# Transformer layer: two attention groups, gated mixing, squared-ReLU feed-forward

A Trainium2 kernel in raw Bass, and a series of changes to it. Each change is traced through the code, then its result is given.

Each engine runs its own instruction stream, and counting semaphores order the streams. The sync engine loads weight slabs into four raw buffers; the scalar engine copies each slab into a float32r high part, and GPSIMD or the vector engine subtracts to get the low part, so that the tensor engine can multiply in split precision. Attention runs in 32 steps of two heads by one query tile: scores go to PSUM, the vector engine adds the bias and takes the maximum, and the normalised probabilities are transposed and multiplied with the values, while gate slabs fill the gaps on the tensor engine. The branch and output products then form the residual x1, which is kept feature-major in rows 0 to 7 of `store` and token-major in rows 8 to 15. The feed-forward part squares the ReLU and forms the down product by seven block products, whose scaled sums are added to the residual rows and stored.

## The inputs

The reference program's inputs, by name, type and shape:

~~~text
x: float32 [1, 512, 1024]
rel_bias: float32 [32, 16]
g_mix: float32 [1, 1024]
w_in: float32 [1, 1024, 4352]
b_gate: float32 [1, 2048]
q_norm_a: float32 [1, 64]
k_norm_a: float32 [1, 64]
q_norm_b: float32 [1, 64]
k_norm_b: float32 [1, 64]
sinks: float32 [1, 8]
w_branch_a: float32 [1, 512, 1024]
w_branch_b: float32 [1, 512, 1024]
w_out: float32 [1, 1024, 1024]
g_ffn: float32 [1, 1024]
w_ff1: float32 [1, 1024, 4096]
w_ff2: float32 [1, 4096, 1024]
~~~

## The kernel

This version passes the check below. Parts that the changes do not touch are left out, as marked.

~~~python
import numpy as np
import concourse.bass as bass
from concourse import mybir
from contextlib import ExitStack
D, S, HD, DFF = 1024, 512, 64, 4096
P = 128
KT = D // P
QT = S // P
NBUCKET, MAXDIST, WINDOW = 32, 2048, 128
EPS = 1e-6
MASK = -1e30
NH = 16
N_QKV, N_GATE, N_BRANCH, N_OUT = 18, 16, 8, 8
G_GATE = N_QKV
G_BRANCH = G_GATE + N_GATE
G_OUT = G_BRANCH + N_BRANCH
G_FF = G_OUT + N_OUT
CHUNKS, TILES = 8, 4
N_FF = CHUNKS * TILES
G_DOWN = G_FF + N_FF
N_SLABS = G_DOWN + N_FF
LATE = G_BRANCH + 2
AHEAD = 7
RAW, WS = 4, 2
FIRST = 2
WARM_UP = 10
QKV_KIND = ["k", "q", "q", "v", "q", "v", "q", "v"] + ["k", "q"] * 4 + ["v"] * 2
QKV_TILE = [0, 1, 2, 0, 3, 1, 4, 2] + [5, 9, 6, 10, 7, 11, 8, 12] + [3, 4]
FIRST_A = 8
Y_B, Y_A = 1, 9
C_MIX, C_FFN, C_BGATE, C_NORM, C_SINK, N_PAR = 0, 8, 16, 32, 36, 44
T_A, T_B, N_TAB = 0, 640, 1024
B11, B12, B21, B22 = range(4)
PRODUCTS = 7
X_BANK, Z_BANK, Y_BANK = 0, 2, 4
BANK_OF = [X_BANK, Z_BANK, Y_BANK, X_BANK, Z_BANK, Y_BANK, Z_BANK]
READ_LAST = [3, 6, 5, 0, 1, 2, 4]
OPENS = (0, 1, 2)
SUM_OF = [None, 1, 3, 0, 3, 1, 2]
SLOT = [0, 1, 2, 3, 0, 1, 2]
FREED_BY = [4, 5, 6, 3, 0, 1, 2]
U_ORDER = [0, 4, 1, 2, 3, 5, 6]
T_UNITS, B_UNITS = (1, 2, 4, 6), (0, 3, 5)
STEPS = 4 * NH // 2
def norm_column(slab):
    return C_NORM + (0 if slab < FIRST_A else 2) + (QKV_KIND[slab] == "q")
def build(nc, x_t, slabs, params, table, onehot, tab_dram, out):
    F32, R = mybir.dt.float32, mybir.dt.float32r
    ALU, ACT = mybir.AluOpType, mybir.ActivationFunctionType
    ctx = ExitStack()
    with ctx:
        def sb(name, shape, dt):
            return ctx.enter_context(nc.sbuf_tensor(name, shape, dt))
        def two(name, shape):
            at = nc.sbuf_base
            first = sb(name, shape, R)
            return first, nc.alloc_sbuf_tensor_at(name + "_again", shape, F32, offset=at)
        def sem(name):
            return ctx.enter_context(nc.semaphore(name))
# ... lines 60 to 79 left out
        bank = [ctx.enter_context(nc.psum_tensor(f"bank{i}", [P, 512], F32)) for i in range(8)]
# ... lines 81 to 86 left out
        fix = store[:, 9, :]
        pre = [store[:, 13, :], store[:, 5, :]]
        sq_hi, sq_lo = [pt_hi[:, j, :] for j in (0, 1)], [pt_lo[:, j, :] for j in (0, 2)]
        pre_v = store[:, 10, :]
        tab = bias_m[0:NH, 0:2, :].rearrange("p a n -> p (a n)")
        hot = probs[0:NBUCKET + 1, 0:2, :].rearrange("p a n -> p (a n)")
        tabw = probs[0:NBUCKET + 1, 2, 0:NH]
        tmp_a, tmp_b = probs[:, 0, :], probs[:, 1, :]
        def flat(block):
            return block.rearrange("p a n -> p (a n)")
        v_block = [v_parts[:, j, :, :, :].rearrange("p t a d -> p (t a d)") for j in range(5)]
        raw_b = [flat(bias_m[:, 0:2, :]), flat(bias_m[:, 2:4, :]),
                 flat(qk_hi_again[:, 8:10, :]), flat(qk_hi_again[:, 10:12, :])]
        t_1, t_2 = flat(qk_lo_again[:, 8:10, :]), flat(qk_lo_again[:, 10:12, :])
        unit_from = [raw_b[B11], t_2, t_1, raw_b[B21], raw_b[B12], raw_b[B22], t_2]
        unit_hi = v_block[0:4]
        unit_lo = [v_block[4], flat(pt_hi[:, 0:2, :]), flat(pt_hi[:, 2:4, :]), flat(pt_lo[:, 0:2, :])]
        u_raw = probs
        def u_block(row, part):
            return u_raw[:, row:row + 3:2, S // 2 * part:S // 2 * (part + 1)]
        def halves(tile):
            return tile.rearrange("p (a n) -> p a n", a=2)
        a11, a12, a21, a22 = u_block(0, 0), u_block(1, 0), u_block(0, 1), u_block(1, 1)
        s_2, s_3 = halves(x_lo_again[:, 7, :]), halves(x_hi_again[:, 7, :])
        s_4 = halves(y_both[:, :])
        u_from = [a11, s_2, a21, a12, s_3, s_4, a22]
        sums = [[store[:, 8 + 2 * (m + 2 * (j // 2)) + j % 2, :] for m in range(2)] for j in range(4)]
        common = [pt_lo_again[:, 2 + m, :] for m in range(2)]
        x1_rows = store[:, 8:16, :].rearrange("p (t a) n -> p t (a n)", a=2)
        ms2, r2 = softmax[:, 0, 0:QT], softmax[:, 1, 0:QT]
        arrived = [sem(f"slab_arrived{i}") for i in range(RAW)]
        x_arrived = [sem(f"x_arrived{i}") for i in range(KT)]
        par_arrived = sem("par_arrived")
        tab_arrived = sem("tab_arrived")
        tab_stored = sem("tab_stored")
        bias_arrived = [sem(f"bias_arrived{i}") for i in range(4)]
        out_stored = sem("out_stored")
        const_ready, ident_ready = sem("const_ready"), sem("ident_ready")
        par_ready = sem("par_ready")
        w_hi_ready, w_lo_ready = sem("w_hi_ready"), sem("w_lo_ready")
        slab_done = sem("slab_done")
        acc_read = sem("acc_read")
        x_hi_ready, x_lo_ready = sem("x_hi_ready"), sem("x_lo_ready")
        xsq_ready, xsum_ready = sem("xsq_ready"), sem("xsum_ready")
# ... lines 131 to 140 left out
        vt_done, v_hi_ready, v_lo_ready = sem("vt_done"), sem("v_hi_ready"), sem("v_lo_ready")
        scores_done, max_ready = sem("scores_done"), sem("max_ready")
        sink_ready, exp_ready = sem("sink_ready"), sem("exp_ready")
        rec_ready, probs_ready = sem("rec_ready"), sem("probs_ready")
        pt_done, pt_hi_ready, pt_lo_ready = sem("pt_done"), sem("pt_hi_ready"), sem("pt_lo_ready")
        pv_done, y_part_ready, y_sum_ready = sem("pv_done"), sem("y_part_ready"), sem("y_sum_ready")
        y_hi_ready, y_lo_ready = sem("y_hi_ready"), sem("y_lo_ready")
        gate_ready = sem("gate_ready")
        part_ready, m_ready = sem("part_ready"), sem("m_ready")
        m_hi_ready, m_lo_ready = sem("m_hi_ready"), sem("m_lo_ready")
        x2_arrived = [sem(f"x2_arrived{i}") for i in range(KT)]
        x1_hi_ready, x1_lo_ready = sem("x1_hi_ready"), sem("x1_lo_ready")
        x1t_done, x1_rows_ready = sem("x1t_done"), sem("x1_rows_ready")
        ms2_ready, r2_ready = sem("ms2_ready"), sem("r2_ready")
        relu_ready, u_ready, s_ready = sem("relu_ready"), sem("u_ready"), sem("s_ready")
        u_hi_ready, u_lo_ready = sem("u_hi_ready"), sem("u_lo_ready")
        b_arrived = [sem(f"b_arrived{i}") for i in range(4)]
        t_ready, t_lo_ready, b_lo_ready = sem("t_ready"), sem("t_lo_ready"), sem("b_lo_ready")
        unit_hi_ready = sem("unit_hi_ready")
        product_done, sum_read = sem("product_done"), sem("sum_read")
        rest_sum_ready = sem("rest_sum_ready")
        out_ready = sem("out_ready")
        def qk_count(slab):
            return sum(kind != "v" for kind in QKV_KIND[:slab])
        def v_count(slab):
            return sum(kind == "v" for kind in QKV_KIND[:slab])
        def read(g):
            return g - N_QKV + 1
        def acc(g):
            return bank[(0, 1, 2, 6, 7)[g % 5]]
        def is_v(g):
            return QKV_KIND[g] == "v"
        N_QK, N_V = qk_count(N_QKV), v_count(N_QKV)
        def key_tiles(i, qt):
            return QT - 1 - qt, min(2, qt + 1) if i < 8 else qt + 1
        HEADS = [slice(0, HD), slice(HD, P)]
        def units(step):
            p, qt = step // QT, QT - 1 - step % QT
            return [(2 * step + e, 2 * p + e, e, qt) for e in range(2)]
        def slot(u):
            return (u % 4) ^ 2
        def reversed_tiles(i, qt):
            k0, nk = key_tiles(i, qt)
            return slice(P * k0, P * (k0 + nk))
        def scores_at(i, e, qt):
            at = S // 2 if (qt % 2 == 0 if i < 8 else qt == 0) else 0
            return bank[3 + e][:, at:at + P * key_tiles(i, qt)[1]]
        def score_steps(step):
            if STEPS // 2 <= step and step % QT < 2:
                return (step,)
            return (step, step + 1) if step % 2 == 0 else ()
        def q_tile(i):
            return (1 + i // 2) if i < 8 else (Y_A + i // 2 - 4)
        def k_tile(i):
            return 0 if i < 8 else 5 + i // 2 - 4
        def y_tile(p):
            return (Y_B + p) if p < 4 else (Y_A + p - 4)
        def branch_banks(n):
            return (bank[3], bank[1]) if n % 2 else (bank[0], bank[4])
        def y_bank(e):
            return bank[2] if e else bank[7]
        def y_part(i):
            return store[0:HD, 14 + i % 2, :] if i < NH - 4 else bias_m[0:HD, i % 2, :]
        def unit_count(k, c):
            return c * PRODUCTS + (k + 1)
        def u_count(k, c):
            return c * PRODUCTS + (U_ORDER.index(k) + 1)
        def product_count(k, m, c):
            return c * (2 * PRODUCTS) + (2 * PRODUCTS + 2 * k + m + 1)
        def freed_count(k, c):
            return product_count(FREED_BY[k], 1, c) - (2 * PRODUCTS if FREED_BY[k] >= k else 0)
        def sum_at(k, m):
            return common[m] if k == 0 else sums[SUM_OF[k]][m]
        def tokens(j, m):
            return m + 2 * (j // 2)
        def factor(j, m):
            t = tokens(j, m)
            return r2[:, t:t + 1]
        def load_first(engine, g):
            engine.dma_start(w_raw[:, g, 0:FIRST * P], slabs[g][:, 0:FIRST * P]).then_inc(first_arrived[g], 16)
        def load_rest(engine, g):
            engine.dma_start(w_raw[:, g, FIRST * P:D], slabs[g][:, FIRST * P:D]).then_inc(arrived[g], 16)
        block = ctx.enter_context(nc.Block())
        @block.sync
        def _(sp):
# ... lines 226 to 233 left out
            def load_bias(i):
# ... lines 235 to 239 left out
                src = bass.AP(tensor=tab_dram.tensor, offset=i * N_TAB + at, ap=[[1, P], [1, n]])
                sp.dma_start(bias_m[:, i % 4, 0:n], src).then_inc(bias_arrived[i % 4], 16)
            sp.dma_start(par[:, :], params).then_inc(par_arrived, 16)
            for k in range(KT):
                sp.dma_start(store[:, k, :], x_t[k]).then_inc(x_arrived[k], 16)
            load_first(sp, 1)
            load_rest(sp, 1)
            sp.dma_start(hot, onehot).then_inc(tab_arrived, 16)
            sp.dma_start(tabw[0:NBUCKET, :], table).then_inc(tab_arrived, 16)
            def load_down(b, src):
                sp.dma_start(raw_b[b], src).then_inc(b_arrived[b], 16)
            def slab_of(c, g):
                if isinstance(c, int):
                    return slabs[c * TILES + g]
                at = sp.snap(c * TILES + g)
                return slabs[bass.ds(at, 1)].rearrange("a p n -> (a p) n")
            for g in range(2, G_FF + AHEAD):
# ... lines 257 to 265 left out
                if G_BRANCH + 6 <= g < G_OUT + 6:
                    n = g - G_BRANCH - 6
                    sp.wait_ge(acc_read, read(G_BRANCH + n))
                    sp.dma_start(store[:, n, :], x_t[n]).then_inc(x2_arrived[n], 16)
                if G_OUT + 5 <= g < G_OUT + 9:
                    if g == G_OUT + 5:
                        sp.wait_ge(max_ready, 2 * STEPS)
                        sp.wait_ge(slab_done, G_OUT)
                    b = (B11, B12, B22, B21)[g - G_OUT - 5]
                    load_down(b, slabs[G_DOWN + b])
                load_slab(g)
            def load_up(j, c):
                src = slab_of(c, G_FF + j)
                sp.wait_ge(w_lo_ready, c * TILES + (G_FF + j - RAW))
                sp.dma_start(w_raw[:, (G_FF + j) % RAW, :], src).then_inc(arrived[(G_FF + j) % RAW], 16)
            def reload(b, k, c):
                src = slab_of(c, G_DOWN + TILES + b)
                sp.wait_ge(product_done, product_count(k, 1, c))
                load_down(b, src)
# ... lines 285 to 294 left out
            for n, (j, m) in enumerate((j, m) for j in (0, 3, 1, 2) for m in range(2)):
                sp.wait_ge(out_ready, n + 1)
                sp.dma_start(out[tokens(j, m)][:, S * (j % 2):S * (j % 2 + 1)], sums[j][m]).then_inc(out_stored, 16)
            sp.wait_ge(out_stored, 16 * 8)
        @block.gpsimd
# ... lines 300 to 304 left out
            def split_lo(g, count, lots=1):
                pool.wait_ge(w_hi_ready, count)
                pool.tensor_tensor(w_lo[:, g % WS, :], w_raw[:, g % RAW, :],
                                   w_hi[:, g % WS, :].bitcast(F32), ALU.subtract).then_inc(w_lo_ready, lots)
            def qk_split_lo(g):
                t, n = QKV_TILE[g], qk_count(g)
                pool.wait_ge(qk_hi_ready, n + 1)
                pool.tensor_tensor(qk_lo[:, t, :], pre[n % 2], qk_hi[:, t, :].bitcast(F32),
                                   ALU.subtract).then_inc(qk_lo_ready, 1)
            def normalise(step):
                for u, i, e, qt in units(step):
                    n = P * key_tiles(i, qt)[1]
                    pool.wait_ge(rec_ready, step + 1)
                    pool.tensor_scalar(probs[:, u % 4, 0:n], probs[:, u % 4, 0:n], rec[:, u % 8:u % 8 + 1], 1.0,
                                       ALU.mult, ALU.mult).then_inc(probs_ready, 1)
            def y_lo(p):
                pool.wait_ge(y_hi_ready, p + 1)
                pool.tensor_tensor(qk_lo[:, y_tile(p), :], y_both[:, :], qk_hi[:, y_tile(p), :].bitcast(F32),
                                   ALU.subtract).then_inc(y_lo_ready, 1)
# ... lines 324 to 340 left out
            def up_lo(j, c):
                split_lo(G_FF + j, c * TILES + (G_FF + j + 3))
            def down_lo(k, c):
                pool.wait_ge(unit_hi_ready, unit_count(k, c))
                pool.tensor_tensor(unit_lo[SLOT[k]], unit_from[k], unit_hi[SLOT[k]].bitcast(F32),
                                   ALU.subtract).then_inc(b_lo_ready, 1)
# ... lines 347 to 357 left out
        def _(act):
            def split_hi(g, c=0):
                act.wait_ge(arrived[g % RAW], 16 * (g // RAW + 1) + c * (16 * TILES // RAW))
                if g >= WS:
                    act.wait_ge(slab_done, c * TILES + (g - WS + 1))
                act.activation(w_hi[:, g % WS, :], w_raw[:, g % RAW, :], ACT.Copy).then_inc(w_hi_ready, 1)
            def hi_part(g, part, loaded):
                act.wait_ge(loaded, 16)
                act.activation(w_hi[:, g, part], w_raw[:, g, part], ACT.Copy).then_inc(w_hi_ready, 1)
# ... lines 367 to 380 left out
            for k in range(KT):
                if k == 3:
                    split_hi(2)
                if k > 4:
                    act.wait_ge(xsum_ready, k - 4)
                act.activation(xsq[k % 4] if k else x_sum, store[:, k, :], ACT.Square).then_inc(xsq_ready, 1)
            def qkv_square(g):
                n = qk_count(g)
# ... lines 389 to 393 left out
            def power(out_, square, in_, ready, count):
                act.activation(out_, in_, ACT.Ln).then_inc(ready, 1)
                act.wait_ge(ready, count - 2)
                act.activation(out_, out_, ACT.Exp, scale=-0.5).then_inc(ready, 1)
                act.wait_ge(ready, count - 1)
                act.activation(square, out_, ACT.Square).then_inc(ready, 1)
            def qkv_hi(g):
                n, t = qk_count(g), QKV_TILE[g]
                act.wait_ge(pre_ready, n + 1)
                act.activation(qk_hi[:, t, :], pre[n % 2], ACT.Copy).then_inc(qk_hi_ready, 1)
            def v_hi(g):
                act.wait_ge(vt_done, v_count(g) + 1)
                act.activation(v_parts[:, QKV_TILE[g], :, 0::2, :],
                               bank[5][:, :].rearrange("p (t e d) -> p t e d", t=QT, e=2),
                               ACT.Copy).then_inc(v_hi_ready, 1)
# ... lines 409 to 449 left out
            def probs_t_hi(step):
                for u, i, e, qt in units(step):
                    keys = reversed_tiles(i, qt)
                    act.wait_ge(pt_done, u + 1)
                    act.activation(pt_hi[:, slot(u), keys], bank[5 + e][:, keys], ACT.Copy).then_inc(pt_hi_ready, 1)
            def gate(n):
                for j in (n, 8 + n):
                    act.wait_ge(acc_read, read(G_GATE + j))
                    act.activation(store[:, j, :], store[:, j, :], ACT.Sigmoid,
                                   bias=par[:, C_BGATE + j:C_BGATE + j + 1]).then_inc(gate_ready, 1)
# ... lines 460 to 465 left out
            def y_hi(p):
                act.wait_ge(y_sum_ready, 2 * p + 2)
                act.activation(qk_hi[:, y_tile(p), :], y_both[:, :], ACT.Copy).then_inc(y_hi_ready, 1)
# ... lines 469 to 493 left out
            def x1_rows_copy(n):
                act.wait_ge(x1t_done, n + 1)
                act.activation(x1_rows[:, :, P * n:P * n + P], bank[n % 5][:, :].rearrange("p (t n) -> p t n", t=QT),
                               ACT.Copy).then_inc(x1_rows_ready, 1)
            for n in range(N_OUT):
                act.wait_ge(acc_read, read(G_OUT + n))
                act.activation(qk_hi[:, n, :], store[:, n, :], ACT.Copy,
                               scale=par[:, C_FFN + n:C_FFN + n + 1]).then_inc(x1_hi_ready, 1)
# ... lines 502 to 504 left out
            def relu(j, c):
                act.wait_ge(slab_done, c * TILES + (G_FF + j + 1))
                act.activation(u_raw[:, j % TILES, :], bank[7 - j % 2][:, :], ACT.Relu).then_inc(relu_ready, 1)
            def square(j, c):
                act.wait_ge(relu_ready, c * TILES + (j + 1))
                u = u_raw[:, j % TILES, :]
                act.activation(u, u, ACT.Square).then_inc(u_ready, 1)
# ... lines 512 to 524 left out
            def mean_squares(t):
                act.activation(flat(store[:, 2 * t:2 * t + 2, :]), x1_rows[:, t, :], ACT.Square,
                               accum_out=ms2[:, t:t + 1]).then_inc(ms2_ready, 1)
            def chunk(c, first=False, last=False):
# ... lines 529 to 534 left out
                if first:
                    act.wait_ge(x1_rows_ready, KT)
                    mean_squares(0)
                    mean_squares(1)
# ... lines 539 to 571 left out
        def _(dve):
# ... lines 573 to 580 left out
            for a in (1, 3):
                col = par[:, C_NORM + a:C_NORM + a + 1]
                dve.tensor_scalar(col, col, HD ** -0.5, None, ALU.mult).then_inc(par_ready, 1)
            sinks = par[:, C_SINK:C_SINK + 8]
            dve.tensor_scalar(sinks, sinks, -1.0, None, ALU.mult).then_inc(par_ready, 1)
            def split_first(g):
                part = slice(0, FIRST * P)
                dve.wait_ge(w_hi_ready, 2 * g + 1)
                dve.tensor_tensor(w_lo[:, g, part], w_raw[:, g, part], w_hi[:, g, part].bitcast(F32),
                                  ALU.subtract).then_inc(first_ready, 1)
            def split_rest(g):
                part = slice(FIRST * P, D)
                dve.wait_ge(w_hi_ready, 2 * g + 2)
                dve.tensor_tensor(w_lo[:, g, part], w_raw[:, g, part], w_hi[:, g, part].bitcast(F32),
                                  ALU.subtract).then_inc(rest_ready, 1)
# ... lines 596 to 625 left out
            def x_mean_square():
                dve.wait_ge(ms_done, 1)
                dve.tensor_scalar(r_inv_sq, bank[5][:, :], EPS, None, ALU.add).then_inc(ms_ready, 1)
                dve.wait_ge(ms_ready, 1)
            def qk_mean(g):
# ... lines 631 to 650 left out
            def v_scale(g):
# ... lines 652 to 654 left out
                if n:
                    dve.wait_ge(vt_done, n)
                dve.tensor_tensor(pre_v[:, ::-1], acc(g)[:, :], r_all[:, :], ALU.mult).then_inc(pre_v_ready, 1)
            def v_split_lo(g):
                t = QKV_TILE[g]
                dve.wait_ge(v_hi_ready, v_count(g) + 1)
                dve.tensor_tensor(v_parts[:, t, :, 1::2, :],
                                  bank[5][:, :].rearrange("p (t e d) -> p t e d", t=QT, e=2),
                                  v_parts[:, t, :, 0::2, :].bitcast(F32),
                                  ALU.subtract).then_inc(v_lo_ready, 1)
            def table_half(h):
                dve.wait_ge(tab_done, h + 1)
                dve.tensor_copy(tab[:, S * h:S * h + S], bank[5][0:NH, :]).then_inc(tab_copied, 1)
# ... lines 668 to 671 left out
            qk_mean(1)
            for g in range(2, N_QKV):
                if g in (10, 11):
                    table_half(g - 10)
                if not is_v(g):
                    qk_split_squares(g)
                else:
                    v_scale(g)
                if g == 2:
                    dve.wait_ge(r_root_ready, 3)
                    refine(r_all[:, :], r_root, r_root_sq, r_inv_sq, r_ready, 2)
                    qk_norm(0)
                    qk_norm(1)
                if is_v(g - 1):
                    v_split_lo(g - 1)
                if g >= 3 and not is_v(g - 1):
                    qk_norm(g - 1)
                if not is_v(g):
                    qk_mean(g)
            def scores_max(u, i, e, qt):
                n = P * key_tiles(i, qt)[1]
                step = u // 2
                dve.wait_ge(scores_done, u + 3 if len(score_steps(step)) == 2 else u + 1)
                if qt == QT - 1:
                    dve.wait_ge(bias_arrived[i % 4], 16 * (i // 4 + 1))
                if u >= 4:
                    dve.wait_ge(pt_done, u - 3)
                dve.tensor_tensor_reduce(
                    out=probs[:, u % 4, 0:n], in0=scores_at(i, e, qt), in1=bias_m[:, i % 4, 0:n],
                    scale=-1.0, scalar=par[:, C_SINK + i:C_SINK + i + 1] if i < 8 else 3e38,
                    op0=ALU.add, op1=ALU.min, accum_out=neg[:, u % 8:u % 8 + 1]).then_inc(max_ready, 1)
            def reciprocals(step):
                dve.wait_ge(exp_ready, 2 * step + 2)
                c = 2 * step % 8
                dve.reciprocal(rec[:, c:c + 2], den[:, c:c + 2]).then_inc(rec_ready, 1)
            def probs_t_lo(u, i, e, qt):
                keys = reversed_tiles(i, qt)
                dve.wait_ge(pt_hi_ready, u + 1)
                dve.tensor_tensor(pt_lo[:, slot(u), keys], bank[5 + e][:, keys], pt_hi[:, slot(u), keys].bitcast(F32),
                                  ALU.subtract).then_inc(pt_lo_ready, 1)
            def gate_scale(j):
                dve.wait_ge(slab_done, G_GATE + j + 1)
                dve.tensor_tensor(store[:, j, :], bank[j % 2][:, :], r_all[:, :],
                                  ALU.mult).then_inc(acc_read, 1)
            def y_sums(p):
                for i in (2 * p, 2 * p + 1):
                    dve.wait_ge(y_part_ready, i + 1)
                    if p:
                        dve.wait_ge(y_lo_ready, p)
                    dve.tensor_tensor(y_both[HEADS[i % 2], :], y_bank(i % 2)[0:HD, :], y_part(i),
                                      ALU.add).then_inc(y_sum_ready, 1)
            def y_lo(p):
                dve.wait_ge(y_hi_ready, p + 1)
                dve.tensor_tensor(qk_lo[:, y_tile(p), :], y_both[:, :], qk_hi[:, y_tile(p), :].bitcast(F32),
                                  ALU.subtract).then_inc(y_lo_ready, 1)
            dve.wait_ge(par_ready, 3)
            for step in range(STEPS + 2):
                if 0 < step <= STEPS:
                    reciprocals(step - 1)
                for e in range(2):
                    if step >= 2:
                        probs_t_lo(*units(step - 2)[e])
                    if step < STEPS:
                        scores_max(*units(step)[e])
                    if step == 0 and e == 1:
                        v_split_lo(N_QKV - 1)
                if step >= 2 and step % 2 == 0:
                    gate_scale((step - 2) // 2)
                if step >= 6 and step % 4 == 2:
                    y_sums(step // 4 - 1)
            y_sums(NH // 2 - 1)
            y_lo(NH // 2 - 1)
            for n in range(N_BRANCH):
                g = G_BRANCH + n
                dve.wait_ge(slab_done, g + 1)
                dve.wait_ge(gate_ready, 2 * n + 2)
                if n:
                    dve.wait_ge(m_lo_ready, n)
                dve.tensor_tensor(tmp_a, branch_banks(n)[1][:, :], store[:, n, :],
                                  ALU.mult).then_inc(part_ready, 1)
                dve.tensor_tensor(tmp_b, branch_banks(n)[0][:, :], store[:, 8 + n, :],
                                  ALU.mult).then_inc(acc_read, 1)
                if g + 2 == LATE:
                    dve.wait_ge(w_hi_ready, LATE + 3)
# ... lines 756 to 758 left out
                dve.wait_ge(part_ready, n + 1)
                dve.wait_ge(acc_read, read(g))
                dve.tensor_tensor(tmp_a, tmp_a, tmp_b, ALU.add).then_inc(m_ready, 1)
                dve.wait_ge(m_hi_ready, n + 1)
                dve.tensor_tensor(x_lo[:, n, :], tmp_a, x_hi[:, n, :].bitcast(F32),
                                  ALU.subtract).then_inc(m_lo_ready, 1)
            for n in range(N_OUT):
# ... lines 766 to 768 left out
                dve.tensor_tensor(store[:, n, :], bank[5 + n % 2][:, :], store[:, n, :],
                                  ALU.add).then_inc(acc_read, 1)
                dve.wait_ge(x1_hi_ready, n + 1)
                dve.scalar_tensor_tensor(out=qk_lo[:, n, :], in0=store[:, n, :],
# ... lines 773 to 787 left out
            def down_lo(k, c):
                dve.wait_ge(unit_hi_ready, unit_count(k, c))
                dve.tensor_tensor(unit_lo[SLOT[k]], unit_from[k], unit_hi[SLOT[k]].bitcast(F32),
                                  ALU.subtract).then_inc(t_lo_ready, 1)
            def u_part_lo(k, c):
                dve.wait_ge(u_hi_ready, u_count(k, c))
                dve.tensor_tensor(halves(x_lo[:, k, :]), u_from[k], halves(x_hi[:, k, :]).bitcast(F32),
                                  ALU.subtract).then_inc(u_lo_ready, 1)
            def u_sums_even(c):
                dve.wait_ge(u_ready, c * TILES + 3)
                dve.tensor_tensor(s_3, a11, a21, ALU.subtract).then_inc(s_ready, 1)
                u_part_lo(0, c)
                u_part_lo(4, c)
# ... lines 801 to 809 left out
            def scaled(j, m, product, ready):
                to = sums[j][m]
                dve.scalar_tensor_tensor(out=to, in0=product, scalar=factor(j, m), in1=to,
                                         op0=ALU.mult, op1=ALU.add).then_inc(ready, 1)
# ... lines 814 to 833 left out
            u_sums(0)
            dve.wait_ge(ms2_ready, QT)
            dve.tensor_scalar(r2, ms2, 1.0 / D, EPS, ALU.mult, ALU.add).then_inc(r2_ready, 1)
            dve.wait_ge(r2_ready, 1)
# ... lines 838 to 862 left out
            def last_products(k, m, ready):
                dve.wait_ge(product_done, product_count(k, m, c))
                scaled(SUM_OF[k], m, bank[BANK_OF[k] + m][:, :], ready)
# ... lines 866 to 879 left out
        def _(pe):
# ... lines 881 to 888 left out
            def weight(g, kt):
                c = slice(P * kt, P * kt + P)
                return w_hi[:, g % WS, c], w_lo[:, g % WS, c]
            def slab_part(g, acc, moving, kts, start=True, stop=True):
                return products(acc[:, :], [weight(g, kt) + moving(kt) for kt in kts], start, stop)
            def from_x(kt):
                return x_hi[:, kt, :], x_lo[:, kt, :]
            def from_qk(kt):
                return qk_hi[:, kt, :], qk_lo[:, kt, :]
# ... lines 898 to 914 left out
            def after(g):
                if is_v(g):
                    v_transpose(g)
                else:
                    head_norm_sum(g)
            def qkv_read(g):
                if is_v(g):
                    pe.wait_ge(pre_v_ready, v_count(g) + 1)
                else:
                    pe.wait_ge(pre_ready, qk_count(g) + 1)
            def table_product(h):
                if h:
                    pe.wait_ge(tab_copied, 1)
                else:
                    pe.wait_ge(tab_arrived, 32)
                    pe.wait_ge(const_ready, 3)
                    pe.wait_ge(v_lo_ready, v_count(8))
                pe.matmul(bank[5][0:NH, :], tabw, hot[:, S * h:S * h + S], start=True, stop=True).then_inc(tab_done, 1)
            def mean_square(total, out_):
                return pe.matmul(out_[:, :], ones[:, :].to_broadcast([P, P]), total, start=True, stop=True)
            pe.wait_ge(const_ready, 1)
# ... lines 936 to 939 left out
            AFTER = {(3, 0): 0, (3, 2): 1, (3, 7): 2, (5, 3): 3}
            AFTER.update({(g, KT - 1): g - 1 for g in range(5, N_QKV)})
            def low_x(kt, stop):
                pe.wait_ge(x_lo_ready, kt + 1)
                return pe.matmul(acc(0)[:, :], weight(0, kt)[0], x_lo[:, kt, :], start=False, stop=stop)
# ... lines 945 to 956 left out
            low_x(KT - 1, True).then_inc(slab_done, 1)
            for g in range(N_QKV):
                if g > 1:
                    pe.wait_ge(w_lo_ready, g)
                if g >= 5:
                    qkv_read(g - 5)
                if g == 0:
                    continue
                for kt in range(KT):
                    if g == 1:
                        if kt < FIRST:
                            pe.wait_ge(first_ready, 2)
                        else:
                            pe.wait_ge(rest_ready, 2)
                    last = slab_part(g, acc(g), from_x, [kt], kt == 0, kt == KT - 1)
                    if (g, kt) == (2, KT - 1):
                        pe.wait_ge(xsum_ready, KT - 1)
                        mean_square(x_sum, bank[5]).then_inc(ms_done, 1)
                    if (g, kt) in AFTER:
                        if AFTER[g, kt] == N_QKV - 2:
                            pe.wait_ge(tab_copied, 2)
                        after(AFTER[g, kt])
                    if (g, kt) in ((10, 2), (11, 2)):
                        table_product(g - 10)
                last.then_inc(slab_done, 1)
            def scores(step):
                steps = score_steps(step)
                if step and steps:
                    pe.wait_ge(max_ready, 2 * step)
                for of in steps:
                    for a in range(3):
                        for u, i, e, qt in units(of):
                            k0, nk = key_tiles(i, qt)
                            q = (qk_lo if a == 1 else qk_hi)[HEADS[e], q_tile(i), P * qt:P * qt + P]
                            k = (qk_lo if a == 2 else qk_hi)[HEADS[e], k_tile(i), P * k0:P * (k0 + nk)]
                            last = pe.matmul(scores_at(i, e, qt), q, k, start=(a == 0), stop=(a == 2))
                            if a == 2:
                                last.then_inc(scores_done, 1)
            def probs_transpose(step):
                for u, i, e, qt in units(step):
                    pe.wait_ge(probs_ready, u + 1)
                    if u >= 2:
                        pe.wait_ge(pt_lo_ready, u - 1)
                    k0, nk = key_tiles(i, qt)
                    for j in range(nk):
                        r = P * (k0 + j)
                        last = pe.transpose(bank[5 + e][:, r:r + P], probs[:, u % 4, P * j:P * j + P], ident[:, :])
                    last.then_inc(pt_done, 1)
            def values(step):
                for (u, i, e, high), (_, _, _, low) in zip(units(step - 1), units(step)):
                    pe.wait_ge(pt_lo_ready, u + 3)
                    if high == QT - 1 and i >= 2:
                        pe.wait_ge(y_sum_ready, i - 1)
                    v = 0 if i < 8 else 1 + i // 2 - 4
                    of = {qt: set(range(key_tiles(i, qt)[0], sum(key_tiles(i, qt)))) for qt in (low, high)}
                    shared = sorted(of[low] & of[high])
                    work = [(r, low, 2) for r in shared] + [(r, qt, 1) for qt in (low, high)
                                                            for r in sorted(of[qt] - set(shared))]
                    for r, qt, count in work:
                        at = e if qt == low else e + 2
                        slots, qs = slice(at, at + 2 * count - 1, 2), slice(P * qt, P * (qt + count))
                        keys = slice(P * r, P * r + P)
                        both = v_parts[:, v, r, 2 * e:2 * e + 2, :].rearrange("p a d -> p (a d)")
                        pe.matmul(y_bank(e)[:, qs], both, pt_hi[:, slots, keys],
                                  start=(count == 2 and r == shared[0]), stop=False, skip_group_check=True)
                        last = pe.matmul(y_bank(e)[0:HD, qs], v_parts[:, v, r, 2 * e, :], pt_lo[:, slots, keys],
                                         start=False, stop=((r, qt, count) == work[-1]), skip_group_check=True)
                    if low == 0:
                        last.then_inc(pv_done, 1)
            def gate_part(j, kts, stop):
                g = G_GATE + j
                if kts[0] == 0:
                    pe.wait_ge(w_lo_ready, g)
                    if j < 2:
                        qkv_read(g - 3)
                    else:
                        pe.wait_ge(acc_read, read(g - 2))
                last = slab_part(g, bank[j % 2], from_x, kts, kts[0] == 0, stop)
                if stop:
                    last.then_inc(slab_done, 1)
            pe.wait_ge(qk_lo_ready, qk_count(FIRST_A))
            pe.wait_ge(ss_read, N_QK)
            for step in range(STEPS):
                if step == 2:
                    pe.wait_ge(pre_ready, N_QK)
                    pe.wait_ge(pre_v_ready, N_V)
                    pe.wait_ge(v_lo_ready, N_V)
                if step == STEPS // 2:
                    pe.wait_ge(qk_lo_ready, N_QK)
                scores(step)
                if step >= 2:
                    probs_transpose(step - 2)
                kts = [0, 1, 2, 3] if step % 2 == 0 else [4, 5, 6, 7]
                gate_part(step // 2, kts, step % 2 == 1)
                if step == 0:
                    after(N_QKV - 1)
                if step >= 3 and step % 2:
                    values(step - 2)
            def branch_b(n, kts=(0, 1, 2, 3)):
                g = G_BRANCH + n
                if kts[0] == 0:
                    pe.wait_ge(w_lo_ready, g)
                    if n == 0:
                        pe.wait_ge(acc_read, read(g - 2))
                    elif n == 1:
                        pe.wait_ge(max_ready, 2 * STEPS)
                    else:
                        pe.wait_ge(acc_read, read(g - 2))
                slab_part(g, branch_banks(n)[0], lambda kt: from_qk(Y_B + kt), kts, kts[0] == 0, kts[-1] == 3)
            def branch_a(n, kts):
                last = slab_part(G_BRANCH + n, branch_banks(n)[1], lambda kt: from_qk(Y_A + kt - 4), kts,
                                 kts[0] == 4, kts[-1] == 7)
                if kts[-1] == 7:
                    last.then_inc(slab_done, 1)
            probs_transpose(STEPS - 2)
            branch_b(0, (0, 1))
            probs_transpose(STEPS - 1)
            branch_b(0, (2, 3))
            values(STEPS - 1)
            pe.wait_ge(max_ready, 2 * STEPS)
            pe.wait_ge(y_lo_ready, NH // 2 - 1)
            branch_a(0, [4, 5, 6])
            branch_b(1)
            pe.wait_ge(y_lo_ready, NH // 2)
            branch_a(0, [7])
            pe.wait_ge(acc_read, read(G_BRANCH - 1))
            branch_a(1, [4, 5, 6, 7])
            for n in range(2, N_BRANCH):
                branch_b(n)
                branch_a(n, [4, 5, 6, 7])
            def out_part(n, kts):
                g = G_OUT + n
                if kts[0] == 0:
                    pe.wait_ge(w_lo_ready, g)
                    if n >= 2:
                        pe.wait_ge(acc_read, read(g - 2))
                for kt in kts:
                    if n == 0:
# ... lines 1095 to 1098 left out
            def x1_transpose(n):
                pe.wait_ge(acc_read, read(G_OUT + n))
                if n >= 5:
                    pe.wait_ge(x1_rows_ready, n - 4)
                for t in range(QT):
                    last = pe.transpose(bank[n % 5][:, P * t:P * t + P], store[:, n, P * t:P * t + P], ident[:, :])
                    if (n, t) == (N_OUT - 2, 0):
                        last.then_inc(product_done, 2 * PRODUCTS)
                last.then_inc(x1t_done, 1)
            out_part(0, range(KT - 1))
            out_part(1, [0, 1])
# ... lines 1110 to 1115 left out
            def up(j, c):
                g = G_FF + j
                pe.wait_ge(w_lo_ready, c * TILES + g)
                if j >= 2:
                    pe.wait_ge(relu_ready, c * TILES + (j - 1))
                slab_part(g, bank[7 - j % 2], from_qk, range(KT)).then_inc(slab_done, 1)
            def product(k, c, final=False):
                if k in T_UNITS:
                    pe.wait_ge(t_lo_ready, c * 4 + (T_UNITS.index(k) + 1))
                else:
                    pe.wait_ge(b_lo_ready, c * 3 + (B_UNITS.index(k) + 1))
                pe.wait_ge(u_lo_ready, u_count(k, c))
                if k == 0:
                    pe.wait_ge(x1_rows_ready, KT)
                high, low = (halves(of[SLOT[k]]) for of in (unit_hi, unit_lo))
                for m in range(2):
                    back = READ_LAST[k]
                    if final and k == 6:
                        pe.wait_ge(out_ready, 3 + m)
                    else:
                        pe.wait_ge(sum_read, product_count(back, m, c) - (2 * PRODUCTS if back >= k else 0))
                    out_ = bank[BANK_OF[k] + m][:, :]
                    for p in range(2):
                        at = slice(S // 2 * p + P * m, S // 2 * p + P * m + P)
                        u_high, u_low = x_hi[:, k, at], x_lo[:, k, at]
                        pe.matmul(out_, u_high, high[:, p, :], start=(k in OPENS and p == 0), stop=False,
                                  skip_group_check=True)
                        pe.matmul(out_, u_high, low[:, p, :], start=False, stop=False, skip_group_check=True)
# ... lines 1144 to 1147 left out
            for kt in range(KT):
                pe.wait_ge(x1_lo_ready, kt + 1)
                last = slab_part(G_FF, bank[7], from_qk, [kt], kt == 0, kt == KT - 1)
            last.then_inc(slab_done, 1)
            x1_transpose(N_OUT - 1)
# ... lines 1153 to 1175 left out
def as_slabs(w):
    n = w.shape[1] // P
    return w.reshape(KT, P, n, P).transpose(2, 1, 0, 3).reshape(n, P, D)
def kernel(**inputs):
# ... lines 1180 to 1199 left out
    def columns(v):
        return v.reshape(-1, P).T
    def twice(v):
        return np.tile(v.reshape(-1, 1), (2, 1))
    params = np.concatenate(
        [columns(a["g_mix"]), columns(a["g_ffn"]), columns(a["b_gate"]), twice(a["k_norm_b"]),
         twice(a["q_norm_b"]), twice(a["k_norm_a"]), twice(a["q_norm_a"]),
         np.tile(a["sinks"].reshape(1, 8)[:, order_b], (P, 1))], axis=1)
# ... lines 1208 to 1215 left out
    aps = [nc.dram_tensor(k, v.shape, F32, kind="ExternalInput").ap() for k, v in arrays.items()]
    tab_dram = nc.dram_tensor("tab_dram", (NH, N_TAB), F32, kind="Internal").ap()
    out = nc.dram_tensor("out", (QT, P, D), F32, kind="ExternalOutput").ap()
# ... lines 1219 to 1222 left out
~~~

## The check

Each version is built for the chip and then run in the instruction-level simulator with its race detector on. The run must end, and the outputs must be finite and agree with the reference within bounds. A version can fail by a data race (a PSUM bank conflict among them), a semaphore race, a deadlock, NaN or inf, wrong values, a read of memory that it has not written, or a refusal by the build. The simulator fills memory that was never written with NaN and refuses most reads of bytes that still belong to an earlier tile.

## Change 1, to the kernel above

~~~diff
--- before.py
+++ after.py
@@ -182,13 +182,33 @@
         def reversed_tiles(i, qt):
             k0, nk = key_tiles(i, qt)
             return slice(P * k0, P * (k0 + nk))
-        def scores_at(i, e, qt):
-            at = S // 2 if (qt % 2 == 0 if i < 8 else qt == 0) else 0
-            return bank[3 + e][:, at:at + P * key_tiles(i, qt)[1]]
-        def score_steps(step):
-            if STEPS // 2 <= step and step % QT < 2:
-                return (step,)
-            return (step, step + 1) if step % 2 == 0 else ()
+        SCORE_GROUPS = [(0, 1, 2), (3, 4, 5), (6, 7, 8), (9, 10, 11), (12, 13, 14), (15, 16)]
+        for at in range(STEPS // 2 + 1, STEPS, QT):
+            SCORE_GROUPS += [(at, at + 1, at + 2)] + [(at + 3,)] * (at + 3 < STEPS)
+        assert [at for group in SCORE_GROUPS for at in group] == list(range(STEPS))
+        def score_group(step):
+            return next(group for group in SCORE_GROUPS if step in group)
+        def score_width(step):
+            _, i, _, qt = units(step)[0]
+            return P * key_tiles(i, qt)[1]
+        def third(group):
+            widths = {at: score_width(at) for at in group}
+            total = sum(widths.values())
+            return next((at for at in reversed(group) if total > S and widths[at] <= S // 2
+                         and total - widths[at] <= S), None)
+        def scores_at(step, e):
+            group = score_group(step)
+            width = score_width(step)
+            if step == third(group):
+                return bank[1][:, S // 2 * e:S // 2 * e + width]
+            at = sum(score_width(of) for of in group if of < step and of != third(group))
+            return bank[3 + e][:, at:at + width]
+        def score_pairs(group):
+            own = [at for at in group if at != third(group)]
+            extra = [at for at in group if at == third(group)]
+            if not extra:
+                return list(zip(own, own))
+            return list(zip(own[:1] + extra + own[1:], own + extra))
         def q_tile(i):
             return (1 + i // 2) if i < 8 else (Y_A + i // 2 - 4)
         def k_tile(i):
@@ -691,13 +711,13 @@
             def scores_max(u, i, e, qt):
                 n = P * key_tiles(i, qt)[1]
                 step = u // 2
-                dve.wait_ge(scores_done, u + 3 if len(score_steps(step)) == 2 else u + 1)
+                dve.wait_ge(scores_done, 2 * (score_group(step)[-1] + 1))
                 if qt == QT - 1:
                     dve.wait_ge(bias_arrived[i % 4], 16 * (i // 4 + 1))
                 if u >= 4:
                     dve.wait_ge(pt_done, u - 3)
                 dve.tensor_tensor_reduce(
-                    out=probs[:, u % 4, 0:n], in0=scores_at(i, e, qt), in1=bias_m[:, i % 4, 0:n],
+                    out=probs[:, u % 4, 0:n], in0=scores_at(step, e), in1=bias_m[:, i % 4, 0:n],
                     scale=-1.0, scalar=par[:, C_SINK + i:C_SINK + i + 1] if i < 8 else 3e38,
                     op0=ALU.add, op1=ALU.min, accum_out=neg[:, u % 8:u % 8 + 1]).then_inc(max_ready, 1)
             def reciprocals(step):
@@ -711,7 +731,7 @@
                                   ALU.subtract).then_inc(pt_lo_ready, 1)
             def gate_scale(j):
                 dve.wait_ge(slab_done, G_GATE + j + 1)
-                dve.tensor_tensor(store[:, j, :], bank[j % 2][:, :], r_all[:, :],
+                dve.tensor_tensor(store[:, j, :], bank[0][:, :], r_all[:, :],
                                   ALU.mult).then_inc(acc_read, 1)
             def y_sums(p):
                 for i in (2 * p, 2 * p + 1):
@@ -726,6 +746,8 @@
                                   ALU.subtract).then_inc(y_lo_ready, 1)
             dve.wait_ge(par_ready, 3)
             for step in range(STEPS + 2):
+                if step >= 2 and step % 2 == 0:
+                    gate_scale((step - 2) // 2)
                 if 0 < step <= STEPS:
                     reciprocals(step - 1)
                 for e in range(2):
@@ -735,8 +757,6 @@
                         scores_max(*units(step)[e])
                     if step == 0 and e == 1:
                         v_split_lo(N_QKV - 1)
-                if step >= 2 and step % 2 == 0:
-                    gate_scale((step - 2) // 2)
                 if step >= 6 and step % 4 == 2:
                     y_sums(step // 4 - 1)
             y_sums(NH // 2 - 1)
@@ -980,16 +1000,18 @@
                         table_product(g - 10)
                 last.then_inc(slab_done, 1)
             def scores(step):
-                steps = score_steps(step)
-                if step and steps:
+                group = score_group(step)
+                if step != group[0]:
+                    return
+                if step:
                     pe.wait_ge(max_ready, 2 * step)
-                for of in steps:
+                for pair in score_pairs(group):
                     for a in range(3):
-                        for u, i, e, qt in units(of):
+                        for u, i, e, qt in (units(of)[e] for e, of in enumerate(pair)):
                             k0, nk = key_tiles(i, qt)
                             q = (qk_lo if a == 1 else qk_hi)[HEADS[e], q_tile(i), P * qt:P * qt + P]
                             k = (qk_lo if a == 2 else qk_hi)[HEADS[e], k_tile(i), P * k0:P * (k0 + nk)]
-                            last = pe.matmul(scores_at(i, e, qt), q, k, start=(a == 0), stop=(a == 2))
+                            last = pe.matmul(scores_at(u // 2, e), q, k, start=(a == 0), stop=(a == 2))
                             if a == 2:
                                 last.then_inc(scores_done, 1)
             def probs_transpose(step):
@@ -1027,15 +1049,16 @@
                 g = G_GATE + j
                 if kts[0] == 0:
                     pe.wait_ge(w_lo_ready, g)
-                    if j < 2:
+                    if j:
+                        pe.wait_ge(acc_read, read(g - 1))
+                    else:
                         qkv_read(g - 3)
-                    else:
-                        pe.wait_ge(acc_read, read(g - 2))
-                last = slab_part(g, bank[j % 2], from_x, kts, kts[0] == 0, stop)
+                last = slab_part(g, bank[0], from_x, kts, kts[0] == 0, stop)
                 if stop:
                     last.then_inc(slab_done, 1)
             pe.wait_ge(qk_lo_ready, qk_count(FIRST_A))
             pe.wait_ge(ss_read, N_QK)
+            qkv_read(N_QKV - 2)
             for step in range(STEPS):
                 if step == 2:
                     pe.wait_ge(pre_ready, N_QK)
@@ -1057,7 +1080,7 @@
                 if kts[0] == 0:
                     pe.wait_ge(w_lo_ready, g)
                     if n == 0:
-                        pe.wait_ge(acc_read, read(g - 2))
+                        pe.wait_ge(acc_read, read(g - 1))
                     elif n == 1:
                         pe.wait_ge(max_ready, 2 * STEPS)
                     else:
~~~

The change computes scores in groups of up to three steps, puts one step of a group in the halves of bank[1], and keeps every gate slab in bank[0]. Two things are to be checked: whether score_pairs keeps the two heads' accumulations in bank[1] apart for every group, and whether scores reads qk_lo only after the qk_lo_ready wait that covers each step of its group.

Steps 0, 1 and 2 are 256 columns wide each, so `third` returns 2, `own` is [0, 1], and `score_pairs` gives (0, 0), (2, 1), (1, 2). Head 0 of step 2 writes `bank[1][:, 0:256]` in the second pair and head 1 writes `bank[1][:, 256:512]` in the third. `HEADS` places their operands on partitions 0 to 63 and 64 to 127, which are two row tiles, and both write all 128 output partitions. Between head 0's `a == 2` matmul and head 1's `a == 0` matmul stand two matmuls and no wait. The PSUM page of the Trainium skill leaves it to software to keep row tiles apart in one bank, and other columns do not help. The two writes race at step 0.

`qk_count(FIRST_A)` is 5, which covers every tile that steps 0 to 15 read. Group (15, 16) is issued before `pe.wait_ge(qk_lo_ready, N_QK)`, but `pre_ready` at 13 stands ahead: tiles 5 and 9 were split before their `pre` buffers were reused, a reuse that the passing kernel already orders. The collision in `bank[1]` decides.

Verdict: it fails with a data race.

Result: the version failed with a data race.

~~~text
PsumBankConflict: PSUM bank conflict (core 0): PE WRITE(bank1) and the earlier PE WRITE(bank1) both use PSUM bank 1, partitions 0-31, and nothing orders them: the earlier instruction is PE instruction #498 and engine PE is only synchronized with PE instructions through #459. PSUM collision: two Tensor Engine matmuls from different row tiles (stationary operands at SBUF partitions 0 and 64, tiling mode 64x128) write the same PSUM bank quadrant (partitions 0-127 and 0-127) without ordering. The PE array runs different row tiles of one tiling mode concurrently; on trn2 this is NRT error 1004 (PSUM_COLLISION) at 4 or more fp32 columns per matmul and silently wrong sums at 1-2 columns. Order the two with a semaphore wait, or put them on different banks. (neuron-cc's scheduler fences such pairs, in a pass concourse does not run; Tile serializes the accesses to each PSUM bank.)
[cut]
~~~

## Change 2, to the kernel above

~~~diff
--- before.py
+++ after.py
@@ -110,7 +110,7 @@
         s_2, s_3 = halves(x_lo_again[:, 7, :]), halves(x_hi_again[:, 7, :])
         s_4 = halves(y_both[:, :])
         u_from = [a11, s_2, a21, a12, s_3, s_4, a22]
-        sums = [[store[:, 8 + 2 * (m + 2 * (j // 2)) + j % 2, :] for m in range(2)] for j in range(4)]
+        sums = [[store[:, 2 * j + m, :] for m in range(2)] for j in range(4)]
         common = [pt_lo_again[:, 2 + m, :] for m in range(2)]
         x1_rows = store[:, 8:16, :].rearrange("p (t a) n -> p t (a n)", a=2)
         ms2, r2 = softmax[:, 0, 0:QT], softmax[:, 1, 0:QT]
@@ -150,7 +150,7 @@
         m_hi_ready, m_lo_ready = sem("m_hi_ready"), sem("m_lo_ready")
         x2_arrived = [sem(f"x2_arrived{i}") for i in range(KT)]
         x1_hi_ready, x1_lo_ready = sem("x1_hi_ready"), sem("x1_lo_ready")
-        x1t_done, x1_rows_ready = sem("x1t_done"), sem("x1_rows_ready")
+        x1t_done, x1_rows_ready, zero_ready = sem("x1t_done"), sem("x1_rows_ready"), sem("zero_ready")
         ms2_ready, r2_ready = sem("ms2_ready"), sem("r2_ready")
         relu_ready, u_ready, s_ready = sem("relu_ready"), sem("u_ready"), sem("s_ready")
         u_hi_ready, u_lo_ready = sem("u_hi_ready"), sem("u_lo_ready")
~~~

The change moves sums from rows 8 to 15 of store to rows 0 to 7 and declares a semaphore zero_ready. Two things are to be checked: whether the rows sums now names hold the x1 residual when scaled first adds to them, and whether the writes of mean_squares to store[:, 2 * t:2 * t + 2, :] are ordered before those additions.

`x1_rows` is `store[:, 8:16, :]`, which `x1_rows_copy` fills with the token-major residual. `sums[j][m]` now names row `2 * j + m`. Rows 0 to 7 held x1 feature by feature until `mean_squares(t)` wrote the Square of `x1_rows[:, t, :]` over `store[:, 2 * t:2 * t + 2, :]`. Row 0, which is `sums[0][0]`, therefore holds the squares of token tile 0; row 2, which is `sums[1][0]`, holds squares of token tile 1, although `tokens(1, 0)` is 0. `scaled` takes `in1=to`, so its first addition adds a product to squares and not to x1.

Each `mean_squares` raises `ms2_ready` once, and `dve.wait_ge(ms2_ready, QT)` asks for all 4 before the vector engine computes `r2`. `scaled` multiplies by `factor(j, m)`, a column of `r2`, so the squares are in place before every addition. The accesses are ordered, and the error is the same on every run.

The output DMA sends `sums[j][m]`, while the residual stays in rows 8 to 15. `zero_ready` is only declared. The output is squares plus the feed-forward sum, which is wrong.

Verdict: it gives wrong values.

Result: the version gave wrong values.

~~~text
output 0 (1, 512, 1024): relative error 1.074e+00 (under 2e-2 is asked for); farthest at (0, 421, 661): 1248.799072265625 for -56.3193359375
~~~

## Change 3, to the kernel above

~~~diff
--- before.py
+++ after.py
@@ -182,13 +182,31 @@
         def reversed_tiles(i, qt):
             k0, nk = key_tiles(i, qt)
             return slice(P * k0, P * (k0 + nk))
-        def scores_at(i, e, qt):
-            at = S // 2 if (qt % 2 == 0 if i < 8 else qt == 0) else 0
-            return bank[3 + e][:, at:at + P * key_tiles(i, qt)[1]]
-        def score_steps(step):
-            if STEPS // 2 <= step and step % QT < 2:
-                return (step,)
-            return (step, step + 1) if step % 2 == 0 else ()
+        SCORE_GROUPS = [(0, 1, 2), (3, 4, 5), (6, 7, 8), (9, 10, 11), (12, 13, 14), (15, 16)]
+        for at in range(STEPS // 2 + 1, STEPS, QT):
+            SCORE_GROUPS += [(at, at + 1, at + 2)] + [(at + 3,)] * (at + 3 < STEPS)
+        assert [at for group in SCORE_GROUPS for at in group] == list(range(STEPS))
+        def score_group(step):
+            return next(group for group in SCORE_GROUPS if step in group)
+        def score_width(step):
+            _, i, _, qt = units(step)[0]
+            return P * key_tiles(i, qt)[1]
+        def third(group):
+            widths = {at: score_width(at) for at in group}
+            total = sum(widths.values())
+            return next((at for at in reversed(group) if total > S and widths[at] <= S // 2
+                         and total - widths[at] <= S), None)
+        def scores_at(step, e):
+            group = score_group(step)
+            width = score_width(step)
+            if step == third(group):
+                return bank[1][:, S // 2 * e:S // 2 * e + width]
+            at = sum(score_width(of) for of in group if of < step and of != third(group))
+            return bank[3 + e][:, at:at + width]
+        def score_pairs(group):
+            own = [at for at in group if at != third(group)]
+            extra = [at for at in group if at == third(group)]
+            return list(zip(extra + own, (extra + own)[::-1] if extra else own))
         def q_tile(i):
             return (1 + i // 2) if i < 8 else (Y_A + i // 2 - 4)
         def k_tile(i):
@@ -691,13 +709,13 @@
             def scores_max(u, i, e, qt):
                 n = P * key_tiles(i, qt)[1]
                 step = u // 2
-                dve.wait_ge(scores_done, u + 3 if len(score_steps(step)) == 2 else u + 1)
+                dve.wait_ge(scores_done, 2 * (score_group(step)[-1] + 1))
                 if qt == QT - 1:
                     dve.wait_ge(bias_arrived[i % 4], 16 * (i // 4 + 1))
                 if u >= 4:
                     dve.wait_ge(pt_done, u - 3)
                 dve.tensor_tensor_reduce(
-                    out=probs[:, u % 4, 0:n], in0=scores_at(i, e, qt), in1=bias_m[:, i % 4, 0:n],
+                    out=probs[:, u % 4, 0:n], in0=scores_at(step, e), in1=bias_m[:, i % 4, 0:n],
                     scale=-1.0, scalar=par[:, C_SINK + i:C_SINK + i + 1] if i < 8 else 3e38,
                     op0=ALU.add, op1=ALU.min, accum_out=neg[:, u % 8:u % 8 + 1]).then_inc(max_ready, 1)
             def reciprocals(step):
@@ -711,7 +729,7 @@
                                   ALU.subtract).then_inc(pt_lo_ready, 1)
             def gate_scale(j):
                 dve.wait_ge(slab_done, G_GATE + j + 1)
-                dve.tensor_tensor(store[:, j, :], bank[j % 2][:, :], r_all[:, :],
+                dve.tensor_tensor(store[:, j, :], bank[0][:, :], r_all[:, :],
                                   ALU.mult).then_inc(acc_read, 1)
             def y_sums(p):
                 for i in (2 * p, 2 * p + 1):
@@ -726,6 +744,8 @@
                                   ALU.subtract).then_inc(y_lo_ready, 1)
             dve.wait_ge(par_ready, 3)
             for step in range(STEPS + 2):
+                if step >= 2 and step % 2 == 0:
+                    gate_scale((step - 2) // 2)
                 if 0 < step <= STEPS:
                     reciprocals(step - 1)
                 for e in range(2):
@@ -735,8 +755,6 @@
                         scores_max(*units(step)[e])
                     if step == 0 and e == 1:
                         v_split_lo(N_QKV - 1)
-                if step >= 2 and step % 2 == 0:
-                    gate_scale((step - 2) // 2)
                 if step >= 6 and step % 4 == 2:
                     y_sums(step // 4 - 1)
             y_sums(NH // 2 - 1)
@@ -980,16 +998,18 @@
                         table_product(g - 10)
                 last.then_inc(slab_done, 1)
             def scores(step):
-                steps = score_steps(step)
-                if step and steps:
+                group = score_group(step)
+                if step != group[0]:
+                    return
+                if step:
                     pe.wait_ge(max_ready, 2 * step)
-                for of in steps:
+                for pair in score_pairs(group):
                     for a in range(3):
-                        for u, i, e, qt in units(of):
+                        for u, i, e, qt in (units(of)[e] for e, of in enumerate(pair)):
                             k0, nk = key_tiles(i, qt)
                             q = (qk_lo if a == 1 else qk_hi)[HEADS[e], q_tile(i), P * qt:P * qt + P]
                             k = (qk_lo if a == 2 else qk_hi)[HEADS[e], k_tile(i), P * k0:P * (k0 + nk)]
-                            last = pe.matmul(scores_at(i, e, qt), q, k, start=(a == 0), stop=(a == 2))
+                            last = pe.matmul(scores_at(u // 2, e), q, k, start=(a == 0), stop=(a == 2))
                             if a == 2:
                                 last.then_inc(scores_done, 1)
             def probs_transpose(step):
@@ -1027,15 +1047,16 @@
                 g = G_GATE + j
                 if kts[0] == 0:
                     pe.wait_ge(w_lo_ready, g)
-                    if j < 2:
+                    if j:
+                        pe.wait_ge(acc_read, read(g - 1))
+                    else:
                         qkv_read(g - 3)
-                    else:
-                        pe.wait_ge(acc_read, read(g - 2))
-                last = slab_part(g, bank[j % 2], from_x, kts, kts[0] == 0, stop)
+                last = slab_part(g, bank[0], from_x, kts, kts[0] == 0, stop)
                 if stop:
                     last.then_inc(slab_done, 1)
             pe.wait_ge(qk_lo_ready, qk_count(FIRST_A))
             pe.wait_ge(ss_read, N_QK)
+            qkv_read(N_QKV - 2)
             for step in range(STEPS):
                 if step == 2:
                     pe.wait_ge(pre_ready, N_QK)
@@ -1057,7 +1078,7 @@
                 if kts[0] == 0:
                     pe.wait_ge(w_lo_ready, g)
                     if n == 0:
-                        pe.wait_ge(acc_read, read(g - 2))
+                        pe.wait_ge(acc_read, read(g - 1))
                     elif n == 1:
                         pe.wait_ge(max_ready, 2 * STEPS)
                     else:
~~~

The change groups scores by up to three steps, splits one step across the halves of bank[1], pairs heads in mirrored order, and gives bank[0] to all gate slabs. Two things are to be checked: whether the two heads' matmuls into bank[1] never overlap in time, and whether the group (15, 16) reads qk_hi and qk_lo tiles only after qk_lo_ready covers them.

For group (0, 1, 2) `third` returns 2, so `extra + own` is [2, 0, 1] and the pairs are (2, 1), (0, 0), (1, 2). Head 0 of step 2 finishes `bank[1][:, 0:256]` in the first pair, and head 1 starts `bank[1][:, 256:512]` in the last. Eight matmuls lie between: one left of (2, 1), six of (0, 0), one of (1, 2). None of them carries a wait, and at step 0 the `max_ready` wait is skipped too. The operands sit on partitions 0 to 63 and 64 to 127; such row tiles may run at the same time, and both heads write the same bank on all 128 partitions. Eight matmuls are a distance and not an ordering, so the two writes race.

Group (15, 16) is issued at step 15, and step 16 reads tiles 5 and 9, the sixth and seventh splits. `pe.wait_ge(qk_lo_ready, N_QK)` comes one step later. `pre_ready` at 13, awaited at step 2, already implies both: write eight and write nine of `pre` reuse the buffers those splits read, an order the passing kernel keeps. The fault is in `bank[1]`, at step 0.

Verdict: it fails with a data race.

Result: the version failed with a data race.

~~~text
PsumBankConflict: PSUM bank conflict (core 0): PE WRITE(bank1) and the earlier PE WRITE(bank1) both use PSUM bank 1, partitions 0-31, and nothing orders them: the earlier instruction is PE instruction #492 and engine PE is only synchronized with PE instructions through #459. PSUM collision: two Tensor Engine matmuls from different row tiles (stationary operands at SBUF partitions 0 and 64, tiling mode 64x128) write the same PSUM bank quadrant (partitions 0-127 and 0-127) without ordering. The PE array runs different row tiles of one tiling mode concurrently; on trn2 this is NRT error 1004 (PSUM_COLLISION) at 4 or more fp32 columns per matmul and silently wrong sums at 1-2 columns. Order the two with a semaphore wait, or put them on different banks. (neuron-cc's scheduler fences such pairs, in a pass concourse does not run; Tile serializes the accesses to each PSUM bank.)
[cut]
~~~

## Change 4, to the kernel above

~~~diff
--- before.py
+++ after.py
@@ -182,13 +182,31 @@
         def reversed_tiles(i, qt):
             k0, nk = key_tiles(i, qt)
             return slice(P * k0, P * (k0 + nk))
-        def scores_at(i, e, qt):
-            at = S // 2 if (qt % 2 == 0 if i < 8 else qt == 0) else 0
-            return bank[3 + e][:, at:at + P * key_tiles(i, qt)[1]]
-        def score_steps(step):
-            if STEPS // 2 <= step and step % QT < 2:
-                return (step,)
-            return (step, step + 1) if step % 2 == 0 else ()
+        SCORE_GROUPS = [(0, 1, 2), (3, 4, 5), (6, 7, 8), (9, 10, 11), (12, 13), (14, 15)]
+        for at in range(STEPS // 2, STEPS, QT):
+            SCORE_GROUPS += [(at,), (at + 1, at + 2, at + 3)]
+        assert [at for group in SCORE_GROUPS for at in group] == list(range(STEPS))
+        def score_group(step):
+            return next(group for group in SCORE_GROUPS if step in group)
+        def score_width(step):
+            _, i, _, qt = units(step)[0]
+            return P * key_tiles(i, qt)[1]
+        def third(group):
+            widths = {at: score_width(at) for at in group}
+            total = sum(widths.values())
+            return next((at for at in reversed(group) if total > S and widths[at] <= S // 2
+                         and total - widths[at] <= S), None)
+        def scores_at(step, e):
+            group = score_group(step)
+            width = score_width(step)
+            if step == third(group):
+                return bank[1][:, S // 2 * e:S // 2 * e + width]
+            at = sum(score_width(of) for of in group if of < step and of != third(group))
+            return bank[3 + e][:, at:at + width]
+        def score_pairs(group):
+            own = [at for at in group if at != third(group)]
+            extra = [at for at in group if at == third(group)]
+            return list(zip(extra + own, (extra + own)[::-1] if extra else own))
         def q_tile(i):
             return (1 + i // 2) if i < 8 else (Y_A + i // 2 - 4)
         def k_tile(i):
@@ -691,13 +709,13 @@
             def scores_max(u, i, e, qt):
                 n = P * key_tiles(i, qt)[1]
                 step = u // 2
-                dve.wait_ge(scores_done, u + 3 if len(score_steps(step)) == 2 else u + 1)
+                dve.wait_ge(scores_done, 2 * (score_group(step)[-1] + 1))
                 if qt == QT - 1:
                     dve.wait_ge(bias_arrived[i % 4], 16 * (i // 4 + 1))
                 if u >= 4:
                     dve.wait_ge(pt_done, u - 3)
                 dve.tensor_tensor_reduce(
-                    out=probs[:, u % 4, 0:n], in0=scores_at(i, e, qt), in1=bias_m[:, i % 4, 0:n],
+                    out=probs[:, u % 4, 0:n], in0=scores_at(step, e), in1=bias_m[:, i % 4, 0:n],
                     scale=-1.0, scalar=par[:, C_SINK + i:C_SINK + i + 1] if i < 8 else 3e38,
                     op0=ALU.add, op1=ALU.min, accum_out=neg[:, u % 8:u % 8 + 1]).then_inc(max_ready, 1)
             def reciprocals(step):
@@ -711,7 +729,7 @@
                                   ALU.subtract).then_inc(pt_lo_ready, 1)
             def gate_scale(j):
                 dve.wait_ge(slab_done, G_GATE + j + 1)
-                dve.tensor_tensor(store[:, j, :], bank[j % 2][:, :], r_all[:, :],
+                dve.tensor_tensor(store[:, j, :], bank[0][:, :], r_all[:, :],
                                   ALU.mult).then_inc(acc_read, 1)
             def y_sums(p):
                 for i in (2 * p, 2 * p + 1):
@@ -726,6 +744,8 @@
                                   ALU.subtract).then_inc(y_lo_ready, 1)
             dve.wait_ge(par_ready, 3)
             for step in range(STEPS + 2):
+                if step >= 2 and step % 2 == 0:
+                    gate_scale((step - 2) // 2)
                 if 0 < step <= STEPS:
                     reciprocals(step - 1)
                 for e in range(2):
@@ -735,8 +755,6 @@
                         scores_max(*units(step)[e])
                     if step == 0 and e == 1:
                         v_split_lo(N_QKV - 1)
-                if step >= 2 and step % 2 == 0:
-                    gate_scale((step - 2) // 2)
                 if step >= 6 and step % 4 == 2:
                     y_sums(step // 4 - 1)
             y_sums(NH // 2 - 1)
@@ -980,16 +998,20 @@
                         table_product(g - 10)
                 last.then_inc(slab_done, 1)
             def scores(step):
-                steps = score_steps(step)
-                if step and steps:
+                group = score_group(step)
+                if step != group[0]:
+                    return
+                if step:
                     pe.wait_ge(max_ready, 2 * step)
-                for of in steps:
+                for pair in score_pairs(group):
+                    if pair[1] == third(group):
+                        pe.wait_ge(scores_done, 2 * group[0] + 1)
                     for a in range(3):
-                        for u, i, e, qt in units(of):
+                        for u, i, e, qt in (units(of)[e] for e, of in enumerate(pair)):
                             k0, nk = key_tiles(i, qt)
                             q = (qk_lo if a == 1 else qk_hi)[HEADS[e], q_tile(i), P * qt:P * qt + P]
                             k = (qk_lo if a == 2 else qk_hi)[HEADS[e], k_tile(i), P * k0:P * (k0 + nk)]
-                            last = pe.matmul(scores_at(i, e, qt), q, k, start=(a == 0), stop=(a == 2))
+                            last = pe.matmul(scores_at(u // 2, e), q, k, start=(a == 0), stop=(a == 2))
                             if a == 2:
                                 last.then_inc(scores_done, 1)
             def probs_transpose(step):
@@ -1027,15 +1049,16 @@
                 g = G_GATE + j
                 if kts[0] == 0:
                     pe.wait_ge(w_lo_ready, g)
-                    if j < 2:
+                    if j:
+                        pe.wait_ge(acc_read, read(g - 1))
+                    else:
                         qkv_read(g - 3)
-                    else:
-                        pe.wait_ge(acc_read, read(g - 2))
-                last = slab_part(g, bank[j % 2], from_x, kts, kts[0] == 0, stop)
+                last = slab_part(g, bank[0], from_x, kts, kts[0] == 0, stop)
                 if stop:
                     last.then_inc(slab_done, 1)
             pe.wait_ge(qk_lo_ready, qk_count(FIRST_A))
             pe.wait_ge(ss_read, N_QK)
+            qkv_read(N_QKV - 2)
             for step in range(STEPS):
                 if step == 2:
                     pe.wait_ge(pre_ready, N_QK)
@@ -1057,7 +1080,7 @@
                 if kts[0] == 0:
                     pe.wait_ge(w_lo_ready, g)
                     if n == 0:
-                        pe.wait_ge(acc_read, read(g - 2))
+                        pe.wait_ge(acc_read, read(g - 1))
                     elif n == 1:
                         pe.wait_ge(max_ready, 2 * STEPS)
                     else:
~~~

The change groups scores by up to three steps, shares bank[1] between the heads of one step with a scores_done wait between them, and keeps gate slabs in bank[0]. Two things are to be checked: whether scores_done at 2 * group[0] + 1 proves that the first head's matmuls into bank[1] have finished, and whether bank[1] has been read out before each group writes it.

Group (0, 1, 2) gives the pairs (2, 1), (0, 0), (1, 2). Each step raises `scores_done` twice, so the steps before a group account for `2 * group[0]`. The group's first increment sits on the `a == 2` matmul of head 0 of the step that `third` returns, the last one of the group that head 0 writes into `bank[1]`. The TensorE page of the Trainium skill states that matmuls complete in program order, so `2 * group[0] + 1` proves that this matmul has finished. Two pairs, four increments, are issued ahead of the wait, so it is met. Of the scores, `bank[3]` holds only head 0's and `bank[4]` only head 1's.

Before the first group, `qkv_read(N_QKV - 2)` waits for `pre_v_ready` at 4, the vector engine's read of slab 16 from `acc(16)`, which is `bank[1]`. Later groups wait for `max_ready` at `2 * step`; each `scores_max` raises it after reading its scores, so every earlier score has been read out. Gate slabs stay in `bank[0]`, and for j above 0 `gate_part` awaits `acc_read` at j, the read of the slab before. Group (16,) begins after the `N_QK` wait.

Verdict: it passes the check.

Result: the version passed the check.

## Change 5, on top of change 4

~~~diff
--- before.py
+++ after.py
@@ -1005,7 +1005,7 @@
                     pe.wait_ge(max_ready, 2 * step)
                 for pair in score_pairs(group):
                     if pair[1] == third(group):
-                        pe.wait_ge(scores_done, 2 * group[0] + 1)
+                        pe.wait_ge(scores_done, 2 * group[0] + 2)
                     for a in range(3):
                         for u, i, e, qt in (units(of)[e] for e, of in enumerate(pair)):
                             k0, nk = key_tiles(i, qt)
~~~

The change raises by one the scores_done count that scores awaits before the pair whose second member is third(group). Two things are to be checked: whether scores_done at 2 * group[0] + 2 proves that the first head's matmuls into bank[1] have finished, and whether matmuls already issued by scores bring scores_done to that count in every group with a third step.

The first pair of a group with a third step raises `scores_done` twice: head 0 of the step that `third` returns, in `bank[1]`, brings it to `2 * group[0] + 1`, and head 1 of the last own step in `bank[4]` to `2 * group[0] + 2`. Steps before the group gave exactly `2 * group[0]`, since `max_ready` at `2 * step` shows that all their scores were read. Matmuls complete in program order, as the TensorE page of the Trainium skill states, so the higher count proves the whole first pair finished, head 0's writes to `bank[1]` included.

`third` returns a step for (0, 1, 2), (3, 4, 5), (6, 7, 8), (9, 10, 11) and for the four groups that start at 17, 21, 25 and 29. Each has three members, so `pair[1] == third(group)` holds only for the third pair. Two pairs, four increments, are issued ahead of it with no wait inside them. For the group at 17 they bring the count from 34 to 38, and the wait asks for 36. In the other groups `third` is None and the wait is not issued. The tensor engine therefore passes every one of these waits.

Verdict: it passes the check.

Result: the version passed the check.
